# A change to a kernel

A Trainium2 kernel in raw Bass. Each change is traced through the code before it is run; then its result is given, and at the end why.

## The inputs

From the reference program:

~~~python
D_MODEL = 1024
BATCH = 1
SEQ = 1024
DEPTH = 1
DEC_BATCH = 1
DEC_SEQ = 64
PAST_LEN = 512
CHUNK = 64
QBLOCK = 128
EPS = 1e-6
MLA_HEADS = 8
Q_LORA = 256
KV_LORA = 128
NOPE_DIM = 64
ROPE_DIM = 32
V_DIM = 64
QK_DIM = NOPE_DIM + ROPE_DIM
ATT_WIDTH = MLA_HEADS * V_DIM
ROPE_BASE = 10000.0
GM_HEADS = 8
GM_HEAD_DIM = 64
GM_WIDTH = GM_HEADS * GM_HEAD_DIM
GM_CHUNK = 128
MIX_WIDTH = ATT_WIDTH + GM_WIDTH
IN_COLS = Q_LORA + KV_LORA + ROPE_DIM + 2 * GM_WIDTH
N_GROUPS = 4
EXPERTS_PER_GROUP = 8
N_EXPERTS = N_GROUPS * EXPERTS_PER_GROUP
TOP_K = 2
D_EXPERT = 256
MOE_BLOCK = 128
kernel_name = "hymba_mla_gmlp_hmoe_stream_step"
_drawn_inputs = setup_inputs
def setup_inputs(seed: int = 0) -> dict:
    key = jax.random.key(seed)
    ks = iter(jax.random.split(key, 40))
    def nrm(shape, scale):
        return jax.random.normal(next(ks), shape, jnp.float32) * scale
    def gain(shape):
        return 1.0 + nrm(shape, 0.02)
    L, D = DEPTH, D_MODEL
    return {
        "x_prompt": nrm((BATCH, SEQ, D), 1.0),
        "x_sample": nrm((DEC_BATCH, DEC_SEQ, D), 1.0),
        "cache_ckv": nrm((L, DEC_BATCH, PAST_LEN, KV_LORA), 1.0),
        "cache_krope": nrm((L, DEC_BATCH, PAST_LEN, ROPE_DIM), 1.0),
        "c_prompt": nrm((BATCH, D), 1.0),
        "c_sample": nrm((DEC_BATCH, D), 1.0),
        "w_ada": nrm((L, D, 6 * D), 0.3 * D ** -0.5),
        "b_ada": nrm((L, 6 * D), 0.01),
        "g_norm_mix": gain((L, D)),
        "w_in": nrm((L, D, IN_COLS), D ** -0.5),
        "g_q_lat": gain((L, Q_LORA)),
        "w_uq": nrm((L, Q_LORA, MLA_HEADS * QK_DIM), Q_LORA ** -0.5),
        "g_kv_lat": gain((L, KV_LORA)),
        "w_ukv": nrm((L, KV_LORA, MLA_HEADS * (NOPE_DIM + V_DIM)), KV_LORA ** -0.5),
        "g_qnorm": gain((L, QK_DIM)),
        "g_knorm": gain((L, QK_DIM)),
        "g_ln_v": gain((L, GM_WIDTH)),
        "b_ln_v": nrm((L, GM_WIDTH), 0.02),
        "w_spatial": nrm((L, GM_HEADS, GM_CHUNK, GM_CHUNK), GM_CHUNK ** -0.5),
        "b_spatial": gain((L, GM_HEADS, GM_CHUNK)),
        "g_out_attn": gain((L, ATT_WIDTH)),
        "g_out_gmlp": gain((L, GM_WIDTH)),
        "w_out": nrm((L, MIX_WIDTH, D), MIX_WIDTH ** -0.5),
        "g_norm_ffn": gain((L, D)),
        "w_router_group": nrm((L, D, N_GROUPS), D ** -0.5),
        "b_router_group": nrm((L, N_GROUPS), 0.01),
        "w_router_expert": nrm((L, D, N_EXPERTS), D ** -0.5),
        "b_router_expert": nrm((L, N_EXPERTS), 0.01),
        "w_gate_e": nrm((L, N_EXPERTS, D, D_EXPERT), D ** -0.5),
        "w_up_e": nrm((L, N_EXPERTS, D, D_EXPERT), D ** -0.5),
        "w_down_e": nrm((L, N_EXPERTS, D_EXPERT, D), D_EXPERT ** -0.5),
    }
def setup_inputs(seed=0):
    import zlib
    import numpy as np
    out = dict(_drawn_inputs(seed))
    spreads = {}
    factors = {'b_ada': 3.529,
     'g_q_lat': 8.0,
     'g_kv_lat': 7.297,
     'g_qnorm': 8.0,
     'g_knorm': 8.0,
     'g_ln_v': 2.8,
     'b_ln_v': 2.97,
     'b_spatial': 8.0,
     'g_out_attn': 8.0,
     'g_out_gmlp': 8.0,
     'g_norm_ffn': 8.0,
     'b_router_group': 8.0,
     'b_router_expert': 8.0}
    for name, (base, spread) in spreads.items():
        noise = np.random.default_rng([zlib.crc32(name.encode()), seed]).standard_normal(out[name].shape)
        drawn = base * np.exp(spread * noise) if base else spread * noise
        out[name] = __import__('jax').numpy.asarray(drawn.astype(out[name].dtype))
    for name, factor in factors.items():
        out[name] = (out[name] * factor).astype(out[name].dtype)
    return out
~~~

## The kernel

This version passes the check below. Parts that the changes do not touch are left out, as marked.

~~~python
from contextlib import ExitStack
import numpy as np
import concourse.bass as bass
from concourse import mybir
F32 = mybir.dt.float32
BF16 = mybir.dt.bfloat16
I32 = mybir.dt.int32
U32 = mybir.dt.uint32
ALU = mybir.AluOpType
ACT = mybir.ActivationFunctionType
AXX = mybir.AxisListType.X
P = 128
D = 1024
KD = D // P
NT = 8
SEQ = NT * P
DEC = 64
# ... lines 18 to 20 left out
H = 8
QL, KVL, RD, ND, VD = 256, 128, 32, 64, 64
QK = ND + RD
# ... lines 24 to 27 left out
NE = NG * EG
# ... lines 29 to 54 left out
SAMPLE = NT
KEYROW = [P * t for t in range(NT)] + [SEQ + PAST] + [SEQ + P * c for c in range(NC_)]
KEYROWS = SEQ + PAST + DEC
KM = ND + RD + NT
# ... lines 59 to 65 left out
    def __call__(self, ins, signal=None):
# ... lines 67 to 70 left out
class Banks:
    def __init__(self, tiles, filled, freed, order, places={}):
        self.tiles, self.filled, self.freed = tiles, filled, freed
        self.at, total, uses = {}, [0] * len(tiles), [0] * len(tiles)
# ... lines 75 to 81 left out
    def claim(self, pe, tag):
        b, _, before = self.at[tag]
# ... lines 84 to 86 left out
    def full(self, ins, tag):
        ins.then_inc(self.filled[self.at[tag][0]], 1)
    def read(self, eng, tag):
        b, use, _ = self.at[tag]
# ... lines 91 to 114 left out
def build_in(nc, a, o, ctx):
# ... lines 116 to 136 left out
    psum = [nc.alloc_psum_tensor(f"bank{i}", [P, 512], F32) for i in range(8)]
# ... lines 138 to 157 left out
    W_out = sb("W_out", [P, KD, D])
# ... lines 159 to 200 left out
    kT = sb("kT", [KM, H, SEQ])
    vall = sb("vall", [P, NT, H * VD])
# ... lines 203 to 211 left out
    mT = sb("mT", [P, KD, P])
    attn = sb("attn", [P, GW])
    h2 = sb("h2", [P, D])
    h2T = sb("h2T", [P, KD, P])
# ... lines 216 to 228 left out
    st2 = sb("st2", [P, 80])
# ... lines 230 to 270 left out
    prob = sb("prob", [P, 2, SEQ])
    probT = sb("probT", [P, 2, NT, P])
    tail_end = cursor[0]
    qT = sb("qT", [KM, 2, H, P])
# ... lines 275 to 384 left out
    s_out1 = {k: sem(f"stored_{k}") for k in ("lat0", "lat1", "k0", "k1", "v0", "v1", "q", "gm", "vs")}
# ... lines 386 to 389 left out
    act_step, dve_step, pool_step = (Signal(sem(f"{n}_step")) for n in ("act", "dve", "pool"))
# ... lines 391 to 393 left out
    seq = [SAMPLE] + list(range(NT))
    LAST = len(seq) - 1
    END = seq[LAST]
    place_of = {t: i for i, t in enumerate(seq)}
# ... lines 398 to 406 left out
    for i, t in enumerate(seq):
        order1 += [(("lat", t), 2 if t == SAMPLE else 1)]
        for kt in kvs(i):
            order1 += kv_use(kt)
        order1 += [(("u", t), 2 if t == SAMPLE else 1), (("latT", t), 1)]
# ... lines 412 to 419 left out
        order1 += [(("gv", t), 2 if t == SAMPLE else 1), (("q0", t), 2), (("q1", t), 2)]
# ... lines 421 to 428 left out
    s_S = [sem(f"scores_ready{i}") for i in range(2)]
    s_nmax = sem("row_max_ready")
    s_prob = sem("probabilities_ready")
    s_PT = sem("probabilities_transposed")
# ... lines 433 to 441 left out
    s_heads = sem("tile_heads_done")
    s_fold = sem("attend_constants_then_router_weights_then_expert_order_then_early_bases_ready")
    s_kmask = sem("key_mask_rows_ready")
    s_qmask = sem("query_mask_rows_ready")
    s_st2 = {k: sem(f"stored_{k}") for k in ("x2_0", "x2_1", "h2")}
    f2 = [sem(f"ring_filled{i}") for i in range(2)]
    e2 = [sem(f"ring_freed{i}") for i in range(2)]
    key_tiles = {SAMPLE: [9 + c for c in range(NC_)] + [SAMPLE]} | {t: [t] for t in range(NT)}
    def strips(ps, t, n):
        if t == SAMPLE:
            return [(ps[j * DEC:(j + 1) * DEC, 0:n // 2], slice(j * n // 2, (j + 1) * n // 2)) for j in range(2)]
# ... lines 453 to 465 stand in the diff
        return t if t < NT else slot0(t) + (kt - 9 if kt >= 9 else NC_)
# ... lines 467 to 496 stand in the diff
    closing = [("W_out", LAST - 1, 4), ("W_out", LAST - 1, 5), ("mT", LAST, 0), ("W_out", LAST - 1, 6), ("W_out", LAST, 0)]
    closing += [("x2T", LAST - 1, 0), ("x2T", LAST - 1, 1), ("W_out", LAST, 1), ("W_out", LAST, 2), ("x2router", LAST - 1, 0), ("x2router", LAST - 1, 1)]
    closing += [("W_out", LAST, 3), ("W_out", LAST, 4), ("x2T", LAST, 0), ("W_out", LAST, 5), ("x2router", LAST, 0), ("W_out", LAST, 6)]
    closing += [("rankB", 0, 0), ("x2T", LAST, 1), ("x2router", LAST, 1)]
    CLOSING_TURNS = [("mT1", LAST), ("x2T0", LAST - 1), ("x2T1", LAST - 1), ("x2T0", LAST), ("x2T1", LAST)]
    turn_of = {tag: i + 1 for i, tag in enumerate(CLOSING_TURNS)}
    def uses(work, s, part):
        t = seq[s]
        if work == "prep":
            return [((f"kT{half}", kt), 1) for kt in key_tiles[t] for half in range(2)] + [((f"qT{half}", t), 1) for half in range(2)]
        if work == "vectors":
            return [(("bc", s, j), 1) for j in (2 * part, 2 * part + 1)]
        if work in ("mT", "h2T"):
            return [((f"{work}{half}", t), 1) for half in range(2)]
        if work == "fold":
            return [("rb", 1)]
        if work == "rankA":
            return [("ranks", 1)]
        if work == "x2T":
            return [((f"x2T{part}", t), 1)]
        if work == "router" or work == "x2router" and part == 0:
            return [(("rt", t), 1)]
        return []
    order2 = uses("prep", 0, 0)
    for s, t in enumerate(seq):
        for h in range(head_steps(s)):
            order2 += [(("PT", t, h, j), 1) for j in range((len(blocks(t)) + 3) // 4)]
            for work in beside(s, h):
                order2 += uses(*work)
    for work in closing:
        order2 += uses(*work)
# ... lines 528 to 566 left out
    prompt_or_sample = lambda t: 1 if t == SAMPLE else 0
    def bcast(ap, shape):
        return ap.broadcast_to(list(shape))
    def store_kv(eng, kt):
        R = P if kt != SAMPLE else DEC
# ... lines 572 to 579 left out
        R = ROWS[t]
# ... lines 581 to 584 left out
        R = ROWS[t]
# ... lines 586 to 590 left out
    def filled(eng, tag):
        b, use, _ = b1.at[tag]
# ... lines 593 to 605 left out
    def _(sp):
# ... lines 607 to 640 left out
        for i, t in enumerate(seq):
# ... lines 642 to 651 left out
            if i == 0:
                sp.dma_start(W_out[:], w["w_out"][0].rearrange("(k p) n -> p k n", p=P)).then_inc(s_wout, 16)
# ... lines 654 to 663 left out
        def new_keys(s):
# ... lines 665 to 675 left out
            if s >= 2:
                sp.wait_ge(s_heads, s - 1)
            for kt in key_tiles[t]:
                r = P if kt != SAMPLE else DEC
                sp.dma_start(vall[:r, kslot(t, kt)], v_d[KEYROW[kt]:KEYROW[kt] + r]).then_inc(s_vl[s % 2], 16)
# ... lines 681 to 687 left out
        sp.dma_start(kT[QK:KM, 1:H, :], bcast(kT[QK:KM, 0:1, :], [NT, H - 1, SEQ])).then_inc(s_kmask, 16)
# ... lines 689 to 721 left out
        sp.wait_ge(s_heads, LAST + 1)
# ... lines 723 to 755 left out
    def _(g):
        do = Serial(g, pool_step)
# ... lines 758 to 760 left out
        do(g.affine_select(out=ident[:], in_=ident[:], compare_op=ALU.not_equal, fill=1.0, base=0, pattern=[[-1, P]], channel_multiplier=1))
# ... lines 762 to 767 left out
        do(g.affine_select(out=tri[:], in_=tri[:], compare_op=ALU.is_gt, fill=0.0, base=0, pattern=[[1, P]], channel_multiplier=-1))
# ... lines 769 to 778 left out
        def rstd(dst, src):
# ... lines 780 to 782 left out
            do(g.tensor_scalar(dst, src, EPS, None, ALU.add))
            g.tensor_tensor(dst, dst, mhalf[:dst.shape[0], 0:dst.shape[1]], ALU.pow).then_inc(s_rs, 1)
        rstd(st[:, 16:20], st[:, 8:12])
        rstd(st[:DEC, 2:3], st[:DEC, 0:1])
        for _ in early_keys:
            rstd(st[:P, 32:40], st[:P, 32:40])
        def tile_rows(kt):
            return DEC if kt == SAMPLE else P
        for i, t in enumerate(seq):
# ... lines 792 to 803 left out
            rstd(st[:R, 50:51], st[:R, 49:50])
            rstd(st[:R, 52:60], st[:R, 52:60])
        filled(g, ("q1", END))
        g.wait_ge(s_rs, n_roots)
        do(g.memset(first_rows[QK:KM, :], 0.0))
# ... lines 809 to 815 stand in the diff
                            ident[QK:KM, QK + t:QK + t + 1], None, ALU.mult).then_inc(s_qmask, 1)
        GT = g.tensor_tensor
        def total(out, a, b, c):
            tree = folded[:].rearrange("p (x y n) -> p x y n", x=a, y=b)
            half = c // 2
# ... lines 821 to 831 left out
        def early_bases():
            for table, out in ((start_of, base[:, 0, :]), (limit_of, limit[:])):
                do(GT(looked[:], ranked[:], bcast(table[:].unsqueeze(1), all4), ALU.mult))
                total((by_place(out), looked[:]), EG, NG, EG)
            for i in range(EARLY):
                do(GT(base[:, i + 1, :], base[:, i, :], early[:, 1, i, :], ALU.add))
# ... lines 838 to 843 stand in the diff
        g.sem_inc(s_kmask, 1)
        rstd(st[:P, 41:42], st[:P, 41:42])
        for s, t in enumerate(seq):
# ... lines 847 to 857 stand in the diff
        rstd(st2[:, 41:42], st2[:, 40:41])
        g.wait_ge(s_x2sq, LAST + 2)
        do(g.tensor_scalar(st2[:, 48:49], st2[:, 44:45], st2[:, 45:46], EPS, ALU.add, ALU.add))
        g.tensor_tensor(st2[:, 48:49], st2[:, 48:49], mhalf[:, 0:1], ALU.pow).then_inc(s_tr, 1)
        g.wait_ge(s_st2["h2"], 16 * (LAST + 1))
# ... lines 863 to 870 left out
        def last_rows_out(k, prompt_idx, sample_idx):
            g.indirect_dma_start(y_p[0], U(prompt_idx), acc[:, (k + 2) % NG], None, bounds_check=SEQ - 1, oob_is_err=False).then_inc(s_ysc[k], 16)
            g.indirect_dma_start(y_s[0], U(sample_idx), acc[:, (k + 2) % NG], None, bounds_check=DEC - 1, oob_is_err=False).then_inc(s_ysc[k], 16)
        at = lambda kind, b: ids[:, kind, b:b + 1]
        def scattered(b):
            g.wait_ge(s_zsc[b % NG], 16 * (b // NG + 1))
        def residual_rows(m):
# ... lines 878 to 885 left out
            rows_in(m % NG, at(TOKEN, m))
        def gathered_before(m):
            return max([m - 2] + [b + 1 for b in range(max(0, m - NG + 1), m) if clashing(b, m)])
        tokens(0, at(TOKEN, 0))
        tokens(1, at(TOKEN, 1))
# ... lines 891 to 894 left out
        for b in (2, 3):
            g.wait_ge(s_xTp, b - 1)
            tokens(b % 2, at(TOKEN, b))
        g.wait_ge(s_tab, 2)
        for b in range(NU):
            if b + 4 < NU:
                g.wait_ge(s_xTp, b + 3)
                tokens(b % 2, at(TOKEN, b + 4))
# ... lines 903 to 906 left out
            first_rows_out(b % NG, at(FIRST, b))
            last_rows_out(b % NG, at(PROMPT_ROW, b), at(SAMPLE_ROW, b))
# ... lines 909 to 934 left out
    def _(pe):
        mm = nc.tensor.matmul
# ... lines 937 to 988 left out
        for j in range(KD):
# ... lines 990 to 995 left out
            if j == 2:
# ... lines 997 to 999 left out
                b1.full(mm(ps[:, 0:4 * RD], ones[0:1, :], grope[0:1].rearrange("p a b -> p (a b)"), start=True, stop=True), "grope")
# ... lines 1001 to 1020 left out
        for i, t in enumerate(seq):
# ... lines 1022 to 1052 left out
            n = H * QK // 2
            ps = [b1.claim(pe, (f"q{half}", t)) for half in range(2)]
            for k, half in [(0, 0), (0, 1), (1, 0), (1, 1)] if t == SAMPLE else [(0, 0), (1, 0), (0, 1), (1, 1)]:
                ins = mm(half_rows(ps[half], t, half)[:, 0:n], latT[:, k, :R], W_uq[:, k, half * n:(half + 1) * n], start=(k == 0), stop=(k == 1))
# ... lines 1057 to 1061 left out
        def freed(bank):
            pe.wait_ge(e1[bank], b1.total[bank])
        pe.wait_ge(s_fold, 1)
        nk, nv = 0, [0, 0]
        def S(s, h):
            t = seq[s]
            R, n = ROWS[t], nkeys(t)
            u = step_at[s, h]
            bank = scores(u)
            k0 = slot0(t) * P
            if h == 0:
                pe.wait_ge(s_qkT, s + 1)
                if s:
                    pe.wait_ge(s_qmask, s)
                if s == 1:
                    pe.wait_ge(s_kmask, 17)
            if u >= 2:
                pe.wait_ge(s_prob, u - 1)
            depth = QK if t == SAMPLE else KM
            for c0 in range(0, n, 512):
# ... lines 1082 to 1088 stand in the diff
            bl = blocks(t)
            u = step_at[s, h]
            pe.wait_ge(s_prob, u + 1)
            for j in range((len(bl) + 3) // 4):
                ps = b2.claim(pe, ("PT", t, h, j))
                for b, r in bl[4 * j:4 * j + 4]:
                    ins = tr(ps[:r, (b % 4) * P:(b % 4 + 1) * P], prob[:, u % 2, b * P:b * P + r], P)
                b2.full(ins, ("PT", t, h, j))
        def O(s, h):
            t = seq[s]
            bl = blocks(t)
            u = step_at[s, h]
            pe.wait_ge(s_PT, u + 1)
            if on_act(s, 1):
                pe.wait_ge(b2.free(("PT", t, h, 1)), b2.at["PT", t, h, 1][2] + 1)
            if h == 0:
                nv[s % 2] += len(key_tiles[t])
                pe.wait_ge(s_vl[s % 2], 16 * nv[s % 2])
# ... lines 1107 to 1113 stand in the diff
                ins.then_inc(s_heads, 1)
        def mT_(s):
            t = seq[s]
            R = ROWS[t]
            pe.wait_ge(s_mrg, s + 1)
            for half in range(2):
                ps = b2.claim(pe, (f"mT{half}", t))
                for j in range(4):
                    ins = tr(ps[:, j * P:j * P + R], merged[:R, s % 2, (4 * half + j) * P:(4 * half + j + 1) * P], R)
                b2.full(ins, (f"mT{half}", t))
        def out_(s, part):
# ... lines 1125 to 1134 left out
            bank = psum[3] if s == LAST and half == 0 else psum[6]
            for k in range(first, end):
                for out, c in strips(bank, seq[s], 512):
                    ins = mm(out, (mT_last if s == LAST else mT)[:, k, :R], W_out[:, k, half * 512 + c.start:half * 512 + c.stop], start=(k == 0), stop=(k == KD - 1))
            if end == KD:
                ins.then_inc(s_y, 1)
        def h2T_(s):
# ... lines 1142 to 1144 left out
            for half in range(2):
                ps = b2.claim(pe, (f"h2T{half}", t))
                for j in range(4):
                    ins = tr(ps[:, j * P:j * P + R], h2[:R, (4 * half + j) * P:(4 * half + j + 1) * P], R)
                b2.full(ins, (f"h2T{half}", t))
        def router(s):
# ... lines 1151 to 1156 left out
            for k in range(KD):
                ins = mm(ps[:R, 0:NG + NE], h2T[:, k, :R], w_r[:, k, :], start=(k == 0), stop=(k == KD - 1))
# ... lines 1159 to 1165 left out
        def x2_router(s, half):
# ... lines 1167 to 1171 left out
            ps = b2.tiles[b2.at[tag][0]]
            for k in range(4 * half, 4 * half + 4):
                ins = mm(ps[:, 0:NG + NE], h2T[:, k, :], w_kp[:, k, :], start=(k == 0), stop=(k == KD - 1))
            if half:
                b2.full(ins, tag)
        def fold():
            pe.wait_ge(s_wr, 96)
            ps = b2.claim(pe, "rb")
            for k in range(KD):
                ins = mm(ps[:, 0:NG + NE], modT[:, 24 + k, 0:1].broadcast_to([P, P]), w_kp[:, k, :], start=(k == 0), stop=(k == KD - 1))
            b2.full(ins, "rb")
        picks = lambda a, b: Et[:, a:b].rearrange("p t e -> p (t e)")
        def rankA():
# ... lines 1185 to 1187 left out
            mm(ps[:, 0:n], tri[:], picks(0, EARLY), start=True, stop=True)
            b2.full(mm(ps[:, n:2 * n], ones[:], picks(0, EARLY), start=True, stop=True), "ranks")
        def rankB():
            pe.wait_ge(s_E, 2)
            mm(psum[2][:, 0:2 * NE], tri[:], picks(EARLY, LAST), start=True, stop=False)
            mm(psum[2][:, NE:2 * NE], ones[:], picks(EARLY, EARLY + 1), start=False, stop=True).then_inc(s_ranks, 1)
            for i in range(EARLY, LAST):
                mm(psum[1][:, 0:NE], ones[:], picks(i, i + 1), start=(i == EARLY), stop=False)
        def rankC():
            pe.wait_ge(s_E, 3)
            mm(psum[1][:, 0:NE], tri[:], picks(LAST, TT9), start=False, stop=True).then_inc(s_ranks, 1)
        def table(a, b, ready):
            pe.wait_ge(s_hot, ready)
            for i in range(a, b):
                R = ROWS[seq[i]]
                for k in range(2):
                    ins = mm(psum[7][:, 0:NU], slot[k][:R, i, :], Bv[:R, k, i, :], start=(i == 0 and k == 0), stop=(i == LAST and k == 1))
            if b == TT9:
                ins.then_inc(s_sums, 1)
        def weight_table(a, b, ready):
            pe.wait_ge(s_hot, ready)
            for i in range(a, b):
                R = ROWS[seq[i]]
                for k in range(2):
                    ins = mm(psum[7][:, NU:3 * NU], slot[k][:R, i, :], Bw[:R, k, i].rearrange("p a b -> p (a b)"), start=(i == 0 and k == 0), stop=(i == LAST and k == 1))
            if b == TT9:
                ins.then_inc(s_sums, 1)
        def prep(s):
            nonlocal nk
            t = seq[s]
            R = ROWS[t]
            for kt in key_tiles[t]:
                r = P if kt != SAMPLE else DEC
                pe.wait_ge(s_ld2["k"][nk % KBUF], 16 * (nk // KBUF + 1))
                for half in range(2):
                    ps = b2.claim(pe, (f"kT{half}", kt))
                    for j in range(4):
                        ins = tr(ps[:QK, j * P:j * P + r], kbuf[:r, nk % KBUF, 4 * half + j, :], r)
                    b2.full(ins, (f"kT{half}", kt))
                nk += 1
            pe.wait_ge(s_ld2["q"][s % 2], 16 * (s // 2 + 1))
            for half in range(2):
                ps = b2.claim(pe, (f"qT{half}", t))
                for j in range(4):
                    ins = tr(ps[:QK, j * P:j * P + R], qbuf[:R, s % 2, 4 * half + j, :], R)
                b2.full(ins, (f"qT{half}", t))
# ... lines 1234 to 1242 left out
        work_of = {"prep": lambda s, i: prep(s), "vectors": rows_of_vectors, "mT": lambda s, i: mT_(s),
                   "W_out": out_, "h2T": lambda s, i: h2T_(s), "router": lambda s, i: router(s), "fold": lambda s, i: fold(),
# ... lines 1245 to 1247 left out
        prep(0)
        mix(LAST)
        freed(0)
        freed(1)
        S(0, 0)
        freed(2)
        freed(3)
# ... lines 1255 to 1261 stand in the diff
            if next_step(s, h, 2):
                S(*next_step(s, h, 2))
            for name, of, part in beside(s, h):
                if name != "mT":
                    work_of[name](of, part)
            if (s or h) and not turning:
                O(*next_step(s, h, -1))
        O(LAST, H - 1)
# ... lines 1270 to 1282 left out
        for i in range(EARLY, TT9):
            ins = mm(psum[2][:, 0:NE], ones[:], picks(i, i + 1), start=(i == EARLY), stop=(i == LAST))
# ... lines 1285 to 1303 left out
        def gu(m):
# ... lines 1305 to 1308 left out
            for k in range(KD):
                for c, n, x in runs(UNITS[m]):
                    ins = mm(out[c:c + n], xT[:, k, c:c + n], WGU[LOADS.index(x) % SLOTS][:, :, k, :], start=(k == 0), stop=(k == KD - 1))
            ins.then_inc(s_gu, 1)
        def gu_over(j):
# ... lines 1314 to 1317 left out
            for k in range(KD):
                ins = mm(out, xT[:, k, :], WGU[0][:, :, k, :], start=(k == 0), stop=(k == KD - 1))
# ... lines 1320 to 1325 left out
        def down(m):
# ... lines 1327 to 1330 left out
            for half in range(2):
                for k in range(2):
                    for c, n, x in runs(UNITS[m]):
                        ins = mm(psum[5 + half][c:c + n], hidT[:, k, c:c + n], WD[LOADS.index(x) % SLOTS][:, k, half * 512:(half + 1) * 512], start=(k == 0), stop=(k == 1))
            ins.then_inc(s_down, 1)
        def down_over(j):
# ... lines 1337 to 1339 left out
            for half in range(2):
                for k in range(2):
                    ins = mm(psum[5 + half][:], hidT[:, k, :], WD[0][:, k, half * 512:(half + 1) * 512], start=(k == 0), stop=(k == 1))
# ... lines 1343 to 1377 left out
        R = ROWS[seq[s]]
# ... lines 1379 to 1382 left out
    def _(act):
        do = Serial(act, act_step)
        A = nc.scalar.activation
        sig = {id(x): Signal(x) for x in (s_ss, s_hTa, s_lat, s_sqk, s_u, s_gv, s_sqq, s_prob, s_x2sq)}
# ... lines 1387 to 1403 left out
        def kv(kt):
# ... lines 1405 to 1415 left out
            act.wait_ge(b1.free(("kv1", kt)), b1.at[("kv1", kt)][2] + 2)
            act.wait_ge(b1.free(("kv0", kt)), b1.at[("kv0", kt)][2] + 2)
# ... lines 1418 to 1422 left out
        def hT_half(i):
# ... lines 1424 to 1436 left out
            act.wait_ge(b1.free(("xT1", t)), b1.at[("xT1", t)][2] + 1)
            act.sem_inc(s_hTa, 1)
        def ada(g):
# ... lines 1440 to 1443 left out
            A(ada_row[0:ADA_ROWS, :], ada_bank[0:ADA_ROWS, :], ACT.Copy).then_inc(s_adac, 1)
        act.wait_ge(s_cache, 32)
        for c in range(NC_):
            do(A(junk[:, 0:KVL], cck[:, c, 0:KVL], ACT.Square, scale=KVL ** -0.5, accum_out=st[:, 8 + c:9 + c]))
# ... lines 1448 to 1459 left out
        for i, t in enumerate(seq):
# ... lines 1461 to 1466 left out
            for rows, c in pieces:
                done(A(lat[:R, i % 2, c], rows, ACT.Copy), b1.free(("lat", t)))
            act.wait_ge(b1.free(("lat", t)), b1.at[("lat", t)][2] + len(pieces))
# ... lines 1470 to 1472 left out
            do(A(junk[:R, 0:QL], lat[:R, i % 2, 0:QL], ACT.Square, scale=QL ** -0.5, accum_out=st[:R, 12:13]))
            do(A(junk[:R, 0:KVL], lat[:R, i % 2, QL:QL + KVL], ACT.Square, scale=KVL ** -0.5, accum_out=st[:R, 13:14]))
# ... lines 1475 to 1485 left out
            for rows, c in pieces:
                done(A(u_sb[:R, i % 2, c], rows, ACT.Gelu_apprx_tanh), b1.free(("u", t)))
            act.wait_ge(b1.free(("u", t)), b1.at[("u", t)][2] + len(pieces))
# ... lines 1489 to 1497 left out
            for rows, c in pieces:
                done(A(gv[:R, c], rows, ACT.Gelu_apprx_tanh), b1.free(("gv", t)))
            act.wait_ge(b1.free(("gv", t)), b1.at[("gv", t)][2] + len(pieces))
# ... lines 1501 to 1503 left out
            for half in range(2):
                ps = b1.read(act, (f"q{half}", t))
                done(A(sq_q[:R, 4 * half:4 * half + 4], half_rows(ps, t, half)[:, 0:384].rearrange("p (h n) -> p h n", n=QK), ACT.Square), b1.free((f"q{half}", t)))
            for half in range(2):
                act.wait_ge(b1.free((f"q{half}", t)), b1.at[(f"q{half}", t)][2] + 1)
            act.sem_inc(s_sqq, 1)
        nk = 0
        def turn(tag, half, dst, r, par=0):
            ps = b2.read(act, tag)
            src = ps[:QK, :].rearrange("p (h n) -> p h n", n=P)[:, :, :r]
            if dst is None:
                ins = A(qT[:QK, par, 4 * half:4 * half + 4, :r], src, ACT.Copy, scale=gqk[0:QK, 0:1])
            else:
                ins = A(kT[:QK, 4 * half:4 * half + 4, dst:dst + r], src, ACT.Copy)
            ins.then_inc(b2.free(tag), 1)
            act.wait_ge(b2.free(tag), b2.at[tag][2] + 1)
        act.wait_ge(s_fold, 1)
        def prep(s):
            t = seq[s]
            for kt in key_tiles[t]:
                r = P if kt != SAMPLE else DEC
                turn(("kT0", kt), 0, kslot(t, kt) * P, r)
# ... lines 1526 to 1532 stand in the diff
        def exps(s, h):
            t = seq[s]
            R, n, u, c = P, nkeys(t), step_at[s, h], sums(s) + h
            act.wait_ge(s_nmax, u + 1)
# ... lines 1537 to 1547 stand in the diff
            A(probT[:, step_at[s, h] % 2, 4:8, :], ps[:].rearrange("p (k n) -> p k n", n=P), ACT.Copy).then_inc(b2.free(tag), 1)
            act.wait_ge(b2.free(tag), b2.at[tag][2] + 1)
        prep(0)
        for s, h in STEPS:
# ... lines 1552 to 1561 stand in the diff
            do(A(rm[:, 6, a:b], rm[:, 6, a:b], ACT.Exp))
            act.sem_inc(s_ry, 1)
        def last_squares(half):
            c = slice(half * 512, (half + 1) * 512)
            act.wait_ge(s_x2, LAST + 1 + half)
            do(A(junk2[:, c], x_att[:, LAST % 2, c], ACT.Square, scale=D ** -0.5, accum_out=st2[:, 44 + half:45 + half]), sig[id(s_x2sq)])
        def turned(name, s):
# ... lines 1569 to 1571 left out
            dst = mT_last if name == "mT1" else h2T
            A(dst[:, 4 * half:4 * half + 4, :], ps[:].rearrange("p (k n) -> p k n", n=P), ACT.Copy).then_inc(b2.free(tag), 1)
            act.wait_ge(b2.free(tag), b2.at[tag][2] + 1)
# ... lines 1575 to 1577 left out
        x2_squares(act, LAST - 1, do, sig)
# ... lines 1579 to 1586 left out
        for v in range(2):
            act.wait_ge(s_gmp, v + 1)
            act.wait_ge(s_h2, LAST + 1)
            for half in range(2):
                do(A(gate_m[:, v, half * 512:(half + 1) * 512], psum[3 + 2 * v + half][:], ACT.Copy))
            act.sem_inc(s_gmr, 1)
        router_exponentials(3, LAST, TT9)
        do(A(sg[0:1, 0:1], ident[0:1, 0:1], ACT.Silu))
        def xT_half(b):
            act.wait_ge(s_xTp, b + 1)
            A(xT[:, 4:8, :], psum[1][:].rearrange("p (k n) -> p k n", n=P), ACT.Copy).then_inc(s_xTa, 1)
            act.wait_ge(s_xTa, b + 1)
        def silu(b):
# ... lines 1600 to 1602 left out
            A(sg[:], psum[2 + b % 2 if isinstance(b, int) else 2][:, 0:DE], ACT.Silu).then_inc(s_sg, 1)
            act.wait_ge(s_sg, b + 1)
        def gate(b, par, free):
# ... lines 1606 to 1608 left out
            A(gate_w[:, par], gate_m[:, 0], ACT.Copy, scale=ww).then_inc(s_gw, 1)
# ... lines 1610 to 1631 left out
    def _(dve):
        do = Serial(dve, dve_step)
        V = nc.vector
# ... lines 1635 to 1641 left out
        def last_read(ins, tag, banks=b1):
            ins.then_inc(banks.free(tag), 1)
            b, _, before = banks.at[tag]
            nread[tag] = nread.get(tag, 0) + 1
            dve.wait_ge(banks.free(tag), before + nread[tag] + (others.get(tag[0] if isinstance(tag, tuple) else tag, 0)))
# ... lines 1647 to 1654 left out
        def ada(g):
# ... lines 1656 to 1658 left out
            bias = vT[:, R_BADA + n * g:R_BADA + n * (g + 1)].rearrange("p (i c) -> p i c", c=4)
# ... lines 1660 to 1882 left out
        def router(s):
# ... lines 1884 to 1890 left out
        def fold():
# ... lines 1892 to 1926 left out
        def one_hots(a, b, k):
# ... lines 1928 to 1938 left out
            if a == 0:
                do(V.memset(E12[DEC:P, :, 0, :], 0.0))
# ... lines 1941 to 1946 left out
        def weights(n, a, b):
            dve.wait_ge(s_ry, n)
            do(V.tensor_reduce(rm[:, 7, a:b], gx[:, a:b], AXX, ALU.add))
# ... lines 1950 to 1955 left out
        def sort_experts():
            do(V.tensor_reduce(count[:], early[:, 1].rearrange("p t e -> p e t"), AXX, ALU.add))
            do(STT(count[:], count[:], float(NE), desc[:], ALU.mult, ALU.add))
            do(TT(ranked[:], bcast(by_group(count[:]).unsqueeze(1), all4), bcast(by_place(count[:]).unsqueeze(3), all4), ALU.is_gt))
            do(V.tensor_reduce(by_place(place_of_expert[:]), ranked[:], AXX, ALU.add))
            do(TT(ranked[:], bcast(by_place(place_of_expert[:]).unsqueeze(3), all4), bcast(iota_f[:, 0:EG].unsqueeze(1).unsqueeze(1), all4), ALU.is_equal))
            signal(s_ranks)
        def place(a, b):
            n = b - a
            over = prod[:, 0, 0:n]
            if a:
                sums = psum[1][:, 0:NE] if a == LAST else psum[2][:, 0:2 * NE]
                do(TT(rankb[:, 0:n], sums.rearrange("p (t e) -> p t e", e=NE), bcast(base[:, EARLY:EARLY + 1, :], [P, n, NE]), ALU.add))
# ... lines 1969 to 1971 left out
            do(V.tensor_reduce(rank[:, :, a:b], prod[:, :, 0:n], AXX, ALU.add))
# ... lines 1973 to 1985 left out
        def mT_(s):
            t = seq[s]
            R = ROWS[t]
            for half in range(1 if s == LAST else 2):
                tag = (f"mT{half}", t)
                ps = b2.read(dve, tag)
                last_read(V.tensor_copy((mT_last if s == LAST else mT)[:, 4 * half:4 * half + 4, :R], ps[:].rearrange("p (k n) -> p k n", n=P)[:, :, :R]), tag, b2)
            signal(s_mT)
        def row_max(s, h):
            t = seq[s]
# ... lines 1996 to 2008 stand in the diff
            R, u = P, step_at[s, h]
            for j in range((len(blocks(t)) + 3) // 4):
                if on_act(s, j):
                    continue
                tag = ("PT", t, h, j)
                ps = b2.read(dve, tag)
                bl = blocks(t)[4 * j:4 * j + 4]
                full = [b for b in bl if b[1] == P]
                part = [b for b in bl if b[1] < P]
                src = ps[:].rearrange("p (k n) -> p k n", n=P)
                ops = []
                if full:
                    ops.append(V.tensor_copy(probT[:, u % 2, 4 * j:4 * j + len(full), :R], src[:, 0:len(full), :R]))
                    if part:
                        do(ops.pop())
                for b, r in part:
                    ops.append(V.tensor_copy(probT[:r, u % 2, b, :R], src[:r, b % 4, :R]))
                last_read(ops[-1], tag, b2)
            signal(s_PT)
        def attention_rows(s):
            t = seq[s]
            R, c = ROWS[t], sums(s)
            if t == SAMPLE:
                do(V.tensor_tensor(st2[:, c:c + 4], st2[:, c:c + 4], st2[:, c + 8:c + 12], ALU.add))
                do(V.reciprocal(st2[:, c:c + 4], st2[:, c:c + 4]))
            else:
                if nkeys(t) > 512:
                    do(V.tensor_tensor(st2[:R, c:c + 8], st2[:R, c:c + 8], st2[:R, c + 8:c + 16], ALU.add))
                do(V.reciprocal(st2[:R, c:c + 8], st2[:R, c:c + 8]))
            dve.wait_ge(s_heads, s + 1)
            if t == SAMPLE:
                for j in range(2):
                    rows = slice(j * DEC, (j + 1) * DEC)
                    do(V.tensor_tensor(attn[:R].rearrange("p (g j n) -> p g j n", j=2, n=VD)[:, :, j], psum[7][rows].rearrange("p (g j n) -> p g j n", j=2, n=VD)[:, :, j],
                                       bcast(st2[rows, c:c + 4].unsqueeze(2), [R, H // 2, VD]), ALU.mult))
            else:
                do(V.tensor_tensor(attn[:].rearrange("p (h n) -> p h n", n=VD), psum[7][:].rearrange("p (h n) -> p h n", n=VD),
                                   bcast(st2[:, c:c + 8].unsqueeze(2), [P, H, VD]), ALU.mult))
            signal(s_Ofree)
            do(V.tensor_tensor_reduce(junk_v2[:R], attn[:R], attn[:R], 1.0 / GW, 0.0, ALU.mult, ALU.add, st2[:R, 42:43]))
            signal(s_ms)
        def attention_scale(s):
# ... lines 2051 to 2053 left out
            do(V.tensor_scalar(merged[:R, s % 2, 0:GW], attn[:R], st2[:R, 42:43], None, ALU.mult))
# ... lines 2055 to 2066 left out
        def work(name, of, part):
            if name == "vectors":
                rows_of_vectors(of, part)
            if name == "W_out" and OUT_PARTS[part][2] == KD:
                residual(of, OUT_PARTS[part][0])
            if name == "h2T":
                h2T_(of)
            if name == "router":
                router(of)
            if name == "fold":
                fold()
            if name == "rankA":
                count_ranks()
        row_max(0, 0)
# ... lines 2081 to 2087 stand in the diff
            for job in beside(s, h):
                work(*job)
            if s == 0 and h == 1:
# ... lines 2091 to 2101 stand in the diff
            if s == LAST and h == 2:
                first_expert(0, EARLY, 0)
            if s == LAST and h == 3:
                one_hots(0, EARLY, 0)
            if s == LAST and h == 5:
                pick_expert(0, EARLY, 1)
# ... lines 2108 to 2149 left out
        def weighted(a, b):
            for i, v in enumerate((vfirst, wtok)):
# ... lines 2152 to 2169 left out
        def overflow_counts():
# ... lines 2171 to 2173 left out
            do(V.tensor_reduce(ovn[:, 0, :], cmp_[:], AXX, ALU.add))
            do(V.tensor_copy(ovn[:, 1, :], ovn[:, 0, :]))
        def overflow_ends():
            src, dst, k = 1, 2, 1
            while k < NE:
                do(V.tensor_copy(ovn[:, dst, 0:k], ovn[:, src, 0:k]))
                do(TT(ovn[:, dst, k:], ovn[:, src, k:], ovn[:, src, 0:NE - k], ALU.add))
                src, dst = dst, src
# ... lines 2182 to 2316 left out
~~~

## The check

Each version is built for the chip and then run in the instruction-level simulator with its race detector on. The run must end, and the outputs must be finite and agree with the reference within bounds. A version can fail by a data race, a semaphore race, a deadlock, NaN or inf, wrong values, a read of memory that it has not written, or a refusal by the build. The simulator fills memory that was never written with NaN and refuses most reads of bytes that still belong to an earlier tile. The race detector takes semaphore waits and drains, with what follows from them, as order. Queue order serves between TensorE's matmuls and transposes, except in the row-tile case below; on another engine it does not order a compute instruction's write after an earlier compute instruction's read, whatever the distance. It also counts as data races, when nothing orders them, two engines on one PSUM bank and 32-partition quadrant, reads included; two matmuls from different row tiles of one tiling mode into one bank and quadrant; and two Pool instructions in which different Q7 cores both read or both write the same 16 partitions, the cores being counted from each operand's start partition. A wait on an engine's compute instruction covers its earlier compute instructions. Most reads of SBUF or PSUM bytes last written under another tensor's name are refused, padding included.

## Change 1, to the kernel above

~~~diff
--- before.py
+++ after.py
@@ -453,13 +453,21 @@
         return [(ps[:, 0:n], slice(0, n))]
     def half_rows(ps, t, half):
         return ps[half * DEC:(half + 1) * DEC] if t == SAMPLE else ps[:]
+    def per_step(t):
+        return {SAMPLE: 2, 0: 4, 1: 2}.get(t, 1)
+    def side_by_side(t):
+        return t != SAMPLE and per_step(t) > 1
     def head_steps(s):
-        return H // 2 if seq[s] == SAMPLE else H
+        return H // per_step(seq[s])
+    SHARES = {(1, 0): (0, 1, 2), (1, 1): (3, 4, 5, 6, 7), (2, 0): (0,), (2, 1): (1, 2), (2, 2): (3, 4), (2, 3): (5, 6, 7)}
+    def shares(s, h):
+        return SHARES.get((s, h), (h,))
     STEPS = [(s, h) for s in range(len(seq)) for h in range(head_steps(s))]
     step_at = {sh: u for u, sh in enumerate(STEPS)}
     next_step = lambda s, h, n: STEPS[step_at[s, h] + n] if step_at[s, h] + n < len(STEPS) else None
     def heads_of(t, h):
-        return [(2 * h + j, j * DEC) for j in range(2)] if t == SAMPLE else [(h, 0)]
+        n = per_step(t)
+        return [(2 * h + j, j * DEC) for j in range(2)] if t == SAMPLE else [(n * h + j, j * nkeys(t)) for j in range(n)]
     def slot0(t):
         return NT - NC_ - 1 if t == SAMPLE else 0
     def kslot(t, kt):
@@ -467,30 +475,34 @@
     def nkeys(t):
         return PAST + DEC if t == SAMPLE else P * (t + 1)
     def blocks(t):
-        n = nkeys(t)
+        n = nkeys(t) * (per_step(t) if side_by_side(t) else 1)
         return [(b, min(P, n - P * b)) for b in range((n + P - 1) // P)]
     OUT_PARTS = [(0, 0, 3), (0, 3, 6), (0, 6, KD), (1, 0, 2), (1, 2, 4), (1, 4, 6), (1, 6, KD)]
     sums = lambda s: 16 if s % 2 == 0 else 64
+    minus_max = lambda s: 0 if s % 2 == 0 else 32
     VECTORS = {(0, 1): (0, 0), (0, 2): (0, 1), (0, 3): (0, 2), (1, 0): (1, 0), (1, 1): (1, 1), (1, 5): (1, 2)}
     RANK_STEP = 6
+    PREPARED = {(0, 1): 1, (0, 3): 2} | {(s, head_steps(s) - 3): s + 1 for s in range(2, LAST)}
+    PREPARED_ACT = {(0, 2): 1, (1, 0): 2} | {(s, head_steps(s) - 2): s + 1 for s in range(2, LAST)}
     def beside(s, h):
         work = []
-        if (s, h) in VECTORS:
-            work += [("vectors", *VECTORS[s, h])]
-        if s == 1 and h == 2:
-            work += [("fold", 0, 0)]
-        if s >= 2 and h < 3:
-            work += [("W_out", s - 2, 4 + h)]
-        if s and h == 3:
-            work += [("mT", s - 1, 0)]
-        if s and h >= 4:
-            work += [("W_out", s - 1, h - 4)]
-        if s >= 2 and h == 6:
-            work += [("h2T", s - 2, 0)]
-        if s >= 2 and h == 7:
-            work += [("router", s - 2, 0)]
-        if s < LAST and h == head_steps(s) - 3:
-            work += [("prep", s + 1, 0)]
+        for i in shares(s, h):
+            if (s, i) in VECTORS:
+                work += [("vectors", *VECTORS[s, i])]
+            if s == 1 and i == 2:
+                work += [("fold", 0, 0)]
+            if s >= 2 and i < 3:
+                work += [("W_out", s - 2, 4 + i)]
+            if s and i == 3:
+                work += [("mT", s - 1, 0)]
+            if s and i >= 4:
+                work += [("W_out", s - 1, i - 4)]
+            if s >= 2 and i == 6:
+                work += [("h2T", s - 2, 0)]
+            if s >= 2 and i == 7:
+                work += [("router", s - 2, 0)]
+        if (s, h) in PREPARED:
+            work += [("prep", PREPARED[s, h], 0)]
         if s == LAST and h == RANK_STEP:
             work += [("rankA", 0, 0)]
         return work
@@ -809,7 +821,7 @@
         do(g.memset(first_rows[QK:KM, 0:DEC], 1.0))
         def query_mask(s):
             t = seq[s]
-            if s >= 2:
+            if s >= 3:
                 g.wait_ge(s_heads, s - 1)
             g.wait_ge(s_rs, n_roots)
             g.tensor_scalar(qT[QK:KM, s % 2], bcast(first_rows[QK:KM].unsqueeze(1), [NT, H, P]),
@@ -838,6 +850,7 @@
             do(GT(rankb[:], base[:, 0:EARLY], early[:, 0], ALU.add))
             g.sem_inc(s_fold, 1)
         query_mask(1)
+        query_mask(2)
         do(g.memset(kT[QK:KM, 0, :], NEG))
         do(g.affine_select(out=kT[QK:KM, 0, :], in_=kT[QK:KM, 0, :], compare_op=ALU.is_ge, fill=0.0, base=-DEC, pattern=[[1, SEQ]], channel_multiplier=-P))
         do(g.affine_select(out=kT[QK:KM, 0, :], in_=kT[QK:KM, 0, :], compare_op=ALU.is_ge, fill=0.0, base=P - 1, pattern=[[-1, SEQ]], channel_multiplier=P))
@@ -847,11 +860,11 @@
             if s:
                 r = ROWS[seq[s - 1]]
                 rstd(st2[:r, 42:43], st2[:r, 42:43])
+            if 2 <= s < LAST:
+                query_mask(s + 1)
             if s >= 2:
                 r = ROWS[seq[s - 2]]
                 rstd(st2[:r, 41:42], st2[:r, 40:41])
-            if 1 <= s < LAST:
-                query_mask(s + 1)
         expert_order()
         rstd(st2[:, 42:43], st2[:, 42:43])
         early_bases()
@@ -1082,7 +1095,8 @@
                 m = min(512, n - c0)
                 out = psum[bank + c0 // 512]
                 for head, at in heads_of(t, h):
-                    ins = mm(out[at:at + R, 0:m], qT[:depth, s % 2, head, :R], kT[:depth, head, k0 + c0:k0 + c0 + m], start=True, stop=True)
+                    dst = out[:R, at:at + m] if side_by_side(t) else out[at:at + R, 0:m]
+                    ins = mm(dst, qT[:depth, s % 2, head, :R], kT[:depth, head, k0 + c0:k0 + c0 + m], start=True, stop=True)
             ins.then_inc(s_S[u % 2], 1)
         def PT(s, h):
             t = seq[s]
@@ -1107,7 +1121,13 @@
             if h == 0 and s:
                 pe.wait_ge(s_Ofree, s)
             wide = len(heads_of(t, h)) * VD
-            for b, r in bl:
+            if side_by_side(t):
+                n = nkeys(t) // P
+                for i, (head, _) in enumerate(heads_of(t, h)):
+                    for b in range(n):
+                        ins = mm(psum[7][:, head * VD:(head + 1) * VD], probT[:, u % 2, i * n + b], vall[:, b, head * VD:(head + 1) * VD],
+                                 start=(b == 0), stop=(b == n - 1))
+            for b, r in [] if side_by_side(t) else bl:
                 ins = mm(psum[7][:, h * wide:(h + 1) * wide], probT[:r, u % 2, b], vall[:r, slot0(t) + b, h * wide:(h + 1) * wide],
                          start=(b == 0), stop=(b == len(bl) - 1))
             if h == head_steps(s) - 1:
@@ -1255,7 +1275,7 @@
         S(0, 1)
         for s, h in STEPS:
             PT(s, h)
-            turning = s and h == 3
+            turning = s and 3 in shares(s, h)
             if turning:
                 O(s, h - 1)
                 mT_(s - 1)
@@ -1526,7 +1546,8 @@
                 turn(("kT1", kt), 1, kslot(t, kt) * P, r)
                 act.sem_inc(s_keys, 1)
             if s >= 2:
-                act.wait_ge(s_heads, s - 1)
+                u = step_at[s - 2, head_steps(s - 2) - 1]
+                act.wait_ge(s_S[u % 2], u // 2 + 1)
             turn(("qT0", t), 0, None, ROWS[t], s % 2)
             turn(("qT1", t), 1, None, ROWS[t], s % 2)
             act.sem_inc(s_qkT, 1)
@@ -1537,11 +1558,16 @@
             if u >= 2:
                 act.wait_ge(s_PT, u - 1)
             bank = scores(u)
-            if n > 512:
-                do(A(prob[:R, u % 2, 0:512], psum[bank][:R, :], ACT.Exp, bias=st2[:R, h:h + 1], accum_out=st2[:R, c:c + 1]))
-                do(A(prob[:R, u % 2, 512:n], psum[bank + 1][:R, 0:n - 512], ACT.Exp, bias=st2[:R, h:h + 1], accum_out=st2[:R, c + 8:c + 9]), sig[id(s_prob)])
+            at = minus_max(s)
+            if side_by_side(t):
+                for i, (head, c0) in enumerate(heads_of(t, h)):
+                    do(A(prob[:R, u % 2, c0:c0 + n], psum[bank][:R, c0:c0 + n], ACT.Exp, bias=st2[:R, at + head:at + head + 1],
+                         accum_out=st2[:R, sums(s) + head:sums(s) + head + 1]), *([sig[id(s_prob)]] if i == len(heads_of(t, h)) - 1 else []))
+            elif n > 512:
+                do(A(prob[:R, u % 2, 0:512], psum[bank][:R, :], ACT.Exp, bias=st2[:R, at + h:at + h + 1], accum_out=st2[:R, c:c + 1]))
+                do(A(prob[:R, u % 2, 512:n], psum[bank + 1][:R, 0:n - 512], ACT.Exp, bias=st2[:R, at + h:at + h + 1], accum_out=st2[:R, c + 8:c + 9]), sig[id(s_prob)])
             else:
-                do(A(prob[:R, u % 2, 0:n], psum[bank][:R, 0:n], ACT.Exp, bias=st2[:R, h:h + 1], accum_out=st2[:R, c:c + 1]), sig[id(s_prob)])
+                do(A(prob[:R, u % 2, 0:n], psum[bank][:R, 0:n], ACT.Exp, bias=st2[:R, at + h:at + h + 1], accum_out=st2[:R, c:c + 1]), sig[id(s_prob)])
         def probabilities_turned(s, h):
             tag = ("PT", seq[s], h, 1)
             ps = b2.read(act, tag)
@@ -1552,10 +1578,10 @@
             exps(s, h)
             if on_act(s, 1):
                 probabilities_turned(s, h)
-            if s >= 2 and h == 3:
+            if s >= 2 and 3 in shares(s, h):
                 x2_squares(act, s - 2, do, sig)
-            if s < LAST and h == head_steps(s) - 2:
-                prep(s + 1)
+            if (s, h) in PREPARED_ACT:
+                prep(PREPARED_ACT[s, h])
         def router_exponentials(n, a, b):
             act.wait_ge(s_rx, n)
             do(A(gx[:, a:b], gx[:, a:b], ACT.Exp))
@@ -1996,13 +2022,18 @@
             u = step_at[s, h]
             R, n, bank = P, nkeys(t), scores(u)
             dve.wait_ge(s_S[u % 2], u // 2 + 1)
-            if n > 512:
+            at = minus_max(s)
+            if side_by_side(t):
+                k = per_step(t)
+                do(V.tensor_reduce(st2[:R, 8:8 + k], psum[bank][:R, 0:k * n].rearrange("p (k n) -> p k n", n=n), AXX, ALU.max))
+                do(V.tensor_scalar(st2[:R, at + k * h:at + k * h + k], st2[:R, 8:8 + k], -1.0, None, ALU.mult))
+            elif n > 512:
                 do(V.tensor_reduce(st2[:R, 8:9], psum[bank][:R, :], AXX, ALU.max))
                 do(V.tensor_reduce(st2[:R, 9:10], psum[bank + 1][:R, 0:n - 512], AXX, ALU.max))
-                do(V.tensor_scalar(st2[:R, h:h + 1], st2[:R, 8:9], st2[:R, 9:10], -1.0, ALU.max, ALU.mult))
+                do(V.tensor_scalar(st2[:R, at + h:at + h + 1], st2[:R, 8:9], st2[:R, 9:10], -1.0, ALU.max, ALU.mult))
             else:
                 do(V.tensor_reduce(st2[:R, 8:9], psum[bank][:R, 0:n], AXX, ALU.max))
-                do(V.tensor_scalar(st2[:R, h:h + 1], st2[:R, 8:9], -1.0, None, ALU.mult))
+                do(V.tensor_scalar(st2[:R, at + h:at + h + 1], st2[:R, 8:9], -1.0, None, ALU.mult))
             signal(s_nmax)
         def PT(s, h):
             t = seq[s]
@@ -2081,7 +2112,7 @@
         row_max(0, 1)
         for s, h in STEPS:
             PT(s, h)
-            if s and h == 3:
+            if s and 3 in shares(s, h):
                 mT_(s - 1)
             if next_step(s, h, 2):
                 row_max(*next_step(s, h, 2))
@@ -2091,11 +2122,11 @@
                 mix(LAST)
             if s == 0 and h == 2:
                 mix_end()
-            if s and h == 0:
+            if s and 0 in shares(s, h):
                 attention_rows(s - 1)
-            if s and h == 1:
+            if s and 1 in shares(s, h):
                 attention_scale(s - 1)
-            if s >= 2 and h == 4:
+            if s >= 2 and 4 in shares(s, h):
                 tail_norm(s - 2)
             if s == LAST and h == 1:
                 pick_group(0, EARLY)
~~~

### Trace

1. The hunks, in order.
 - `per_step`, `side_by_side`, `head_steps`, `heads_of`, `blocks`: prompt tile 0 takes 4 heads per step and tile 1 takes 2, as column groups of one score bank.
 - `shares`, `PREPARED`, `PREPARED_ACT`, `beside`: the work beside each step is redistributed, so the order of b2 tags changes.
 - `minus_max`: the negated row maxima alternate between st2 columns 0-7 and 32-39.
 - Pool: `query_mask(2)` goes before the loop; the later masks come after the `st2[:r, 42:43]` roots; s_heads is now waited from s=3.
 - PE: `S` writes column groups, `O` has a per-head loop, and `turning` uses `shares`.
 - ACT: `prep` waits on s_S instead of s_heads; `exps` has a per-head form; the place of prep changes.
 - DVE: `row_max` reduces k groups into columns 8 to 8+k; mT_, attention_rows, attention_scale and tail_norm are moved by `shares`.

2. Step numbers. `seq` is [8, 0, 1, ..., 7], so s=0 is the sample. `head_steps` gives 4, 2, 4, then 8 from s=3 on. Thus s=0 has u=0..3, s=1 has u=4,5, s=2 has u=6..9, and (3,0) is u=10. Formerly (1,0) was u=4 and (2,0) was u=12. Buffers that alternate by s%2 with a margin of eight steps now have a margin of two steps at s=1.

3. Score shapes. Tile 0: offsets 0, 128, 256, 384 with n=128 fill exactly 512 columns of one bank. Tile 1: offsets 0 and 256 with n=256 fill the same. `out[:R, at:at + m]` stays in one bank. Each matmul is a complete group (start and stop both True) on disjoint columns; the Trainium skill's PSUM page says that start clears bits, not data, so earlier columns survive. `blocks` gives 4 blocks of 128 in both cases, hence one PT bank, and `i * n + b` in `O` picks blocks 0..3 with n=1 or 2. `vall[:, b, ...]` uses slots 0 and 1, the tile's own key slots. This closes.

4. Does `row_max` spill its scratch? k=4 uses columns 8-11, k=2 uses 8-9, below column 16. The outputs `at + k * h` are 32..39 at s=1 and 0..7 at s=2. The reduction reads one PSUM operand and writes SBUF, which is legal. Whether columns 32-39 have another user on a left-out line is not decided. The printed ones are 40-42, 44, 45, 48, and the sums at 16-31 and 64-79.

5. Does the moved work deadlock PE? S(4) is issued at u=2 and waits s_qkT 2, which ACT posts in prep(1) after exps(2); PE's prep(1) was at u=1. S(6) is issued at u=4 and waits s_qkT 3, posted in prep(2) after exps(4); PE's prep(2) was at u=3, and exps(4) needs S(4) and PT(2), both earlier. S(10) at u=8 waits prep(3), which ACT does after exps(8), and PE's prep(3) at u=7. Tag order in `order2` follows `beside`, and in shares (3,4,5,6,7) and (3,4) mT stands first, as PE issues it. No cycle is seen in the printed lines.

6. Is qT overwritten too early? ACT's prep(2) writes qT parity 0 after waiting for `s_S[u % 2]` of u=3: s_S[1] at least 2, which is S(1) and S(3). Every earlier S has completed in PE's order too, so the sample's queries have been read. `query_mask(2)` writes rows QK:KM of parity 0; the sample reads only `qT[:depth]` with depth QK=96, so those rows are untouched by it. `query_mask(3)` waits s_heads 2, after tile 0. This closes.

7. The softmax sums. `sums(s)` is unchanged: 16 for even s. At s=0 the exps leave their accumulators in columns 16-19 and 24-27. Their consumer is `attention_rows(0)`: `V.tensor_tensor(st2[:, c:c + 4], st2[:, c:c + 4], st2[:, c + 8:c + 12], ALU.add)`, the reciprocal, then reads of `st2[rows, c:c + 4]`. The next writer of columns 16 on is exps(2,0), by `accum_out=st2[:R, sums(s) + head:...]`, heads 0 and 1, columns 16 and 17. That is now u=6, only two steps after (1,0). What holds it back?

8. DVE at u=4, (1,0), in queue order: PT(4) signals s_PT to 5; `row_max(*next_step(s, h, 2))` is row_max(2,0), which signals s_nmax to 7; then the `beside` work for shares 0, 1, 2 (vectors twice and fold); then `if s and 0 in shares(s, h): attention_rows(s - 1)`. So both signals precede the reading of columns 16-19.

9. ACT at u=6: `act.wait_ge(s_nmax, u + 1)` is 7, and `act.wait_ge(s_PT, u - 1)` is 5. Both are met before attention_rows(0) starts. ACT's preceding items are exps(4), prep(2) and exps(5). exps(5) needs s_nmax 6 and s_PT 4, both older. prep(2) needs the PE transposes of u=3 and s_S. None of these needs anything that DVE issues after row_max(2,0).

10. Could PE supply the order, through S(6)? S(2,0) is issued at u=4 before `beside` and before O(0,3). It waits s_qkT 3, s_qmask 2 and s_prob 5. s_qmask 2 comes from `query_mask(2)`, now before the Pool loop, whose former s_heads wait is gone for s=2. s_Ofree is waited only in O(1,0), at u=5. So the path to exps(2,0) does not pass through s_heads 1 or s_Ofree 1.

11. Could the reverse order hold, making the accesses ordered but the values wrong? attention_rows(0) would have to follow exps(2,0). Its wait is s_heads 1, from O(0,3), which needs PT(3) and the work beside (1,0), not s_prob 7. Its first add even precedes the s_heads wait. The two are therefore concurrent: ACT writes st2 columns 16-17 while DVE adds, inverts and multiplies by them. In time DVE also has two vector parts and fold ahead of the read, so the overwrite is quite possible.

12. The same question at the other steps. exps(3,0), u=10, writes 64 on; attention_rows(1) is at u=6, and s_nmax 11 is posted at u=8 after it, so that is ordered. exps(4,0) against attention_rows(2) at u=10: s_nmax for (4,0), u=18, comes at u=16, ordered. For minus_max, row_max(2,0) overwrites columns 0-1 after PT(4), which needed s_prob 5 and hence the exps of s=0. Only the sums at s=2 lose their margin.

13. Remaining places. `O` at (1,1) runs O(1,0) before mT_(0); mT_ needs s_mrg 1 from attention_scale(0), done at u=4, and O(0,3) was issued at u=4, so nothing blocks.

14. Ranking. The one fault found is the unordered pair on st2 columns 16-17 between ACT's exps(2,0) and DVE's attention_rows(0); no semaphore chain links them in either direction, so it holds on every schedule. Wrong sample rows could follow, but the race detector should report the pair first. The forecast is a data race.

Verdict before the run: it fails with a data race (chance of passing: 5 in 100).

### Result

The version failed with a data race.

~~~text
RaceCondition: Single-core race (core 0)
READ(st2_121) without proper synchronization with prior op WRITE(st2_121) which is Activation instruction #234, but this READ is only synchronized with Activation instructions through #229.
Prior Instruction I-7264 : ACT Activation wait:S[probabilities_transposed]>=5 out=[dt.float32@prob_157_set:[[2048, 128], [1, 256]], dt.float32@st2_121_set+16:[[80, 128], [1, 1]]] in=[dt.float32@bank0_set:[[512, 128], [1, 256]], dt.float32@st2_121_set:[[80, 128], [1, 1]], 1, 0] func=ActivationFunctionType.Exp  update:S[act_step]++1
Current Instruction I-9318 : DVE TensorTensor out=[dt.float32@st2_121_set+16:[[80, 128], [1, 4]]] in=[dt.float32@st2_121_set+16:[[80, 128], [1, 4]], dt.float32@st2_121_set+24:[[80, 128], [1, 4]]] op=AluOpType.add  update:S[dve_step]++1
~~~

## Trying a fix

Steps 7 and 14 already found this: Activation #234 is exps(2,0), head 0, writing st2 column 16; the DVE add of columns 16 to 19 is attention_rows(0), covered only through #229. The repair gives s=2 separate columns, 72 to 79, so no new wait is needed.

~~~diff
--- before.py
+++ after.py
@@ -479,5 +479,5 @@
         return [(b, min(P, n - P * b)) for b in range((n + P - 1) // P)]
     OUT_PARTS = [(0, 0, 3), (0, 3, 6), (0, 6, KD), (1, 0, 2), (1, 2, 4), (1, 4, 6), (1, 6, KD)]
-    sums = lambda s: 16 if s % 2 == 0 else 64
+    sums = lambda s: 72 if s == 2 else 16 if s % 2 == 0 else 64
     minus_max = lambda s: 0 if s % 2 == 0 else 32
     VECTORS = {(0, 1): (0, 0), (0, 2): (0, 1), (0, 3): (0, 2), (1, 0): (1, 0), (1, 1): (1, 1), (1, 5): (1, 2)}
~~~

Tile 1 has 256 keys, so its eight sums end exactly at column 79 of 80. At s=1 and s=3 only columns 64 to 71 are used; s=5 first needs 72 to 79, long after attention_rows(2). Columns 16 on are next written at s=4, behind attention_rows(0). No wait is added. The risk is a hidden second fault: a left-out user of st2 columns 32 to 39, or another margin shortened from eight steps to two. Chance of passing: 77 in 100.

The patched version failed with a data race.

~~~text
RaceCondition: Serialization hazard (Pool instruction with Q7 core 0 reading SBUF partitions 96-111 then Pool instruction with Q7 core 6 reading SBUF partitions 96-111): the earlier instruction is Pool instruction #216 and engine Pool is only synchronized with Pool instructions through #215 when the current instruction issues; two Q7 cores both reading, or both writing, the same 16 SBUF partitions at the same time can corrupt data and hang the Pool engine (seen on trn2 hardware). Make the Pool engine wait for the earlier instruction's completion before it issues the current one.
Earlier instruction:
[cut]
~~~

### A second try, on top of the first

The st2 message is gone; a fault it hid now shows, on Pool alone. The names are cut off. Operands starting at partition QK=96 use core 0 for 96-111, those starting at 0 use core 6. So #216 is likely the tensor_scalar of query_mask, which only signals s_qmask, and the current instruction the tensor_scalar of `rstd(st2[:r, 41:42], st2[:r, 40:41])`. The change moved the loop's mask ahead of that root. Formerly the next root was column 42 of the next tile, whose data likely came through that tile's scores, which wait on s_qmask. Pool must wait for the mask itself. Masks run for s=1 to LAST, one increment each, so waiting for count s inside query_mask serves every call, without moving the mask back behind the 41 root.

~~~diff
--- before.py
+++ after.py
@@ -827,4 +827,5 @@
             g.tensor_scalar(qT[QK:KM, s % 2], bcast(first_rows[QK:KM].unsqueeze(1), [NT, H, P]),
                             ident[QK:KM, QK + t:QK + t + 1], None, ALU.mult).then_inc(s_qmask, 1)
+            g.wait_ge(s_qmask, s)
         GT = g.tensor_tensor
         def total(out, a, b, c):
~~~

After each mask Pool waits for that mask's own completion, so the next root cannot overlap it. The counts are 1 to LAST in call order, and each later increment comes after the wait, so neither a deadlock nor a semaphore race should follow. Roots before a mask are already covered by the s_rs wait, and their order is unchanged. The remaining risk is a third fault in left-out lines, where margins shrank at s=1 and s=2. Chance of passing: 80 in 100.

The patched version passed the check.

The second run confirms both repairs, in the simulator only, since the patched version was not run on a chip. They cure the faults and keep the change. The Pool message's instruction names are cut off, so the pair was inferred from the code: the mask's `tensor_scalar` and the root of column 41 behind it. That the added wait lets the version pass agrees with this. The wait after `query_mask(1)` adds nothing, as the second mask starts at partition 96 too. The guess "that tile's scores" misplaces the old link: in the code it is the following tile's scores, issued before the last `O` behind that root.

## Why change 1 failed

Two engines touching the same bytes, at least one of them writing, need a semaphore chain between them, as the Trainium skill's overview says of unsynchronised access. In the passing kernel (2,0) was u = 12 and its row maximum was signalled at u = 10, long after the read at u = 4.

For Pool the rule is that queue order does not hold Q7 cores together. Two instructions whose operands start at different partitions may both read, or both write, the same 16 partitions with different cores. Where they do, a wait for the earlier one's completion or an explicit drain must stand between them.

A chip could compute wrong values: an early write would replace some of the sample's softmax sums (not run).

The trace in hindsight. Steps 7 to 11 decided the first fault. Step 8's order, with both signals posted before `attention_rows(0)`, is the heart of it.

Step 10 has one false phrase: "`s_Ofree` is waited only in O(1,0)". The code waits in every `O` with `h == 0 and s`; O(1,0) is merely the first, so its conclusion stands.

Step 14 found one fault, but the first try's run showed a second. Step 1 lists the move of the masks, yet no step asks which Q7 cores the neighbouring Pool instructions use.

Step 4 left open whether columns 32-39 have another user on a left-out line. The patched version passes with those columns, in the simulator only.

To carry over. When a change cuts the steps per tile and a buffer alternates by tile parity, check that each new writer's semaphore waits still come after the last read of the same columns two tiles earlier, because a look-ahead signal may be posted before that read. When a change moves a Pool instruction, check the start partitions and the extent of the operands of its new neighbours, where neither a wait for the earlier one's completion nor an explicit drain stands between.
